# A change to a kernel

A Trainium2 kernel in raw Bass. Each change is traced through the code before it is run; then its result is given, and at the end why.

## The inputs

From the reference program:

~~~python
D_MODEL = 1024
BATCH = 1
SEQ = 512
DEPTH = 2
CHUNK = 64
N_MIXERS = 2
HEAD_DIM_GDN = 128
N_HEADS_GDN = D_MODEL // HEAD_DIM_GDN
GDN_DIM = N_HEADS_GDN * HEAD_DIM_GDN
CONV_K = 4
HEAD_DIM_FOX = 64
N_HEADS_FOX = D_MODEL // HEAD_DIM_FOX
FOX_DIM = N_HEADS_FOX * HEAD_DIM_FOX
Q_BLOCK = 128
N_GROUPS = 4
EXPERTS_PER_GROUP = 8
TOP_K = 2
D_EXPERT = D_MODEL // 4
EPS = 1e-6
kernel_name = 'hybrid_gdn_fox_hmoe_adaln'
_drawn_inputs = setup_inputs
def setup_inputs(seed: int = 0) -> dict:
    key = jax.random.key(seed)
    ks = jax.random.split(key, 24)
    nrm = lambda k, shape, s: jax.random.normal(k, shape, jnp.float32) * s
    n_a = (DEPTH + 1) // N_MIXERS
    n_b = DEPTH // N_MIXERS
    gdn_in = 4 * GDN_DIM + 2 * N_HEADS_GDN
    fox_in = 4 * FOX_DIM + N_HEADS_FOX
    dt = jnp.exp(jax.random.uniform(ks[7], (n_a, N_HEADS_GDN), jnp.float32,
                                    minval=math.log(1e-3), maxval=math.log(1e-1)))
    return {
        'x': nrm(ks[0], (BATCH, SEQ, D_MODEL), 1.0),
        'c': nrm(ks[1], (BATCH, D_MODEL), 1.0),
        'ada_w': nrm(ks[2], (DEPTH, D_MODEL, 6 * D_MODEL), 0.5 * D_MODEL ** -0.5),
        'ada_b': nrm(ks[3], (DEPTH, 6 * D_MODEL), 0.02),
        'gdn_w_in': nrm(ks[4], (n_a, D_MODEL, gdn_in), D_MODEL ** -0.5),
        'gdn_conv': nrm(ks[5], (n_a, CONV_K, 3 * GDN_DIM), CONV_K ** -0.5),
        'gdn_a_log': jnp.log(jax.random.uniform(ks[6], (n_a, N_HEADS_GDN), jnp.float32, minval=1.0, maxval=16.0)),
        'gdn_dt_bias': dt + jnp.log(-jnp.expm1(-dt)),
        'gdn_norm': 1.0 + nrm(ks[8], (n_a, HEAD_DIM_GDN), 0.02),
        'gdn_w_out': nrm(ks[9], (n_a, GDN_DIM, D_MODEL), GDN_DIM ** -0.5),
        'fox_w_in': nrm(ks[10], (n_b, D_MODEL, fox_in), D_MODEL ** -0.5),
        'fox_b_f': 3.0 + nrm(ks[11], (n_b, N_HEADS_FOX), 0.5),
        'fox_q_norm': 1.0 + nrm(ks[12], (n_b, HEAD_DIM_FOX), 0.02),
        'fox_k_norm': 1.0 + nrm(ks[13], (n_b, HEAD_DIM_FOX), 0.02),
        'fox_w_out': nrm(ks[14], (n_b, FOX_DIM, D_MODEL), FOX_DIM ** -0.5),
        'moe_w_group': nrm(ks[15], (DEPTH, D_MODEL, N_GROUPS), D_MODEL ** -0.5),
        'moe_b_group': nrm(ks[16], (DEPTH, N_GROUPS), 0.01),
        'moe_w_router': nrm(ks[17], (DEPTH, D_MODEL, N_GROUPS * EXPERTS_PER_GROUP), D_MODEL ** -0.5),
        'moe_b_router': nrm(ks[18], (DEPTH, N_GROUPS * EXPERTS_PER_GROUP), 0.01),
        'moe_w_gate_up': nrm(ks[19], (DEPTH, N_GROUPS, EXPERTS_PER_GROUP, D_MODEL, 2 * D_EXPERT), D_MODEL ** -0.5),
        'moe_w_down': nrm(ks[20], (DEPTH, N_GROUPS, EXPERTS_PER_GROUP, D_EXPERT, D_MODEL), D_EXPERT ** -0.5),
        'final_norm': 1.0 + nrm(ks[21], (D_MODEL,), 0.02),
    }
def setup_inputs(seed=0):
    import zlib
    import numpy as np
    out = dict(_drawn_inputs(seed))
    spreads = {}
    factors = {'gdn_norm': 6.449,
     'fox_b_f': 21.624,
     'fox_q_norm': 33.433,
     'fox_k_norm': 30.823,
     'moe_b_group': 30.096,
     'moe_b_router': 26.563,
     'final_norm': 7.515}
    for name, (base, spread) in spreads.items():
        noise = np.random.default_rng([zlib.crc32(name.encode()), seed]).standard_normal(out[name].shape)
        drawn = base * np.exp(spread * noise) if base else spread * noise
        out[name] = __import__('jax').numpy.asarray(drawn.astype(out[name].dtype))
    for name, factor in factors.items():
        out[name] = (out[name] * factor).astype(out[name].dtype)
    return out
~~~

## The kernel

This version passes the check below. Parts that the changes do not touch are left out, as marked.

~~~python
from contextlib import ExitStack
import numpy as np
import concourse.bass as bass
from concourse import mybir
F32 = mybir.dt.float32
F32R = mybir.dt.float32r
I32 = mybir.dt.int32
ALU = mybir.AluOpType
ACT = mybir.ActivationFunctionType
AX_X = mybir.AxisListType.X
P = 128
T, D = 512, 1024
NT, KD = T // P, D // P
H = 8
# ... lines 15 to 20 left out
ADA_W = 256
ADA_FIRST = 8
ADA_PER_HEAD = 8
ADA_HEADS = 5
# ... lines 25 to 63 left out
class Link:
    def __init__(self, eng, sem, passed=None):
        self.eng, self.sem, self.base, self.k, self.passed = eng, sem, 0, 0, passed
    def __call__(self, ins):
# ... lines 68 to 70 left out
        if self.passed is not None and not isinstance(self.base, int):
# ... lines 72 to 80 left out
def after(eng, sem, n):
    if not isinstance(n, int) or n > 0:
        eng.wait_ge(sem, n)
def build(nc, x, rows, ada_w, ada_b, gdn_w, gdn_ab, gdn_a_log, gdn_dt_bias, gdn_w_out,
          fox_w, fox_f, fox_b_f, fox_w_out, moe_rout_w, moe_rout_b, moe_w_gate_up, moe_w_down, final_norm, out):
    ctx = ExitStack()
    with ctx:
# ... lines 88 to 97 left out
        ada_rows = nc.dram_tensor("ada_rows", (12, 4, ADA_W), F32, kind="Internal").ap()
# ... lines 99 to 114 left out
        Dr = sb("Dr", [P, 2, 2048])
# ... lines 116 to 123 left out
        before = sb("before", [P, P])
# ... lines 125 to 150 left out
        ada_acc = sb("ada_acc", [P, 2, ADA_W])
        ada_bias = sb("ada_bias", [P, 2, ADA_W])
# ... lines 153 to 183 left out
        def first_item(a):
            rows_of = lambda slot: Wr[:, slot].rearrange("p k n -> p (k n)")
            return (rows_of(1), rows_of(3), arena, Dr[:].rearrange("p s n -> p (s n)"))[a // 2][:, (a % 2) * 2048:(a % 2) * 2048 + 2048]
# ... lines 187 to 272 left out
        down_w = [Dr[:, 0, :], Dr[:, 1, :], hT_rows[:, 0:2048], hT_rows[:, 2048:4096], shift_scale[:].rearrange("p s d -> p (s d)")]
# ... lines 274 to 282 left out
        PS = [ctx.enter_context(nc.psum_tensor(f"PS{i}", [P, 512], F32)) for i in range(8)]
# ... lines 284 to 294 left out
        ada_part, first_rows_ok = sem("ada_part"), sem("first_rows_ok")
        h_mod, ab_ps = sem("h_mod"), sem("ab_ps")
        ab_steps = sem("ab_steps")
        ada_ps, ada_rowok = sem("ada_ps"), sem("ada_rowok")
        ada_out = sems("ada_out", 2)
# ... lines 300 to 303 left out
        moe_w_from = (0, 0, 0, 0, 16 * 6 * ADA_HEADS)
        moe_d = sems("moe_d", 2) + [small_in, small2_in, ada_in[1]]
        moe_d_from = (0, 0, 16 * 4, 16 * 6, 16 * 4 * ADA_HEADS)
# ... lines 307 to 317 left out
        diff_ok, dT_ok, egb_ok = sem("diff_ok"), sem("dT_ok"), sem("egb_ok")
        qg_ok = sem("qg_ok")
        v_ps, k_ps, kq_ps = sem("v_ps"), sem("k_ps"), sem("kq_ps")
        vb_ok, kd_ok, at_ok, qkt_ok, xt_ok = sem("vb_ok"), sem("kd_ok"), sem("at_ok"), sem("qkt_ok"), sem("xt_ok")
# ... lines 322 to 350 left out
        def _(sp):
# ... lines 352 to 354 left out
            def ada_load(item, q, slot):
                load(Dr[:, slot, :], ada_w[item, q], ada_in[slot])
            def bias_load(item, s):
                load(ada_bias[0:97:32, item % 2, :], ada_b[item], s)
            def section_loads(w, h, slot, s):
                load(Wr[:, slot].rearrange("p k n -> p (k n)"), w[ds(h, 1)].rearrange("a p n -> p (a n)"), s)
# ... lines 361 to 366 left out
            for a in range(ADA_FIRST):
                load(first_item(a), ada_w[a // 4, a % 4], ada_first[a // 2])
                if a == 3:
                    section_loads(gdn_w, 0, 0, mix_w[0])
            load(nega[:], gdn_a_log[0].partition_broadcast(P), small2_in)
            load(dtb[:], gdn_dt_bias[0].partition_broadcast(P), small2_in)
            load(bfb[:], fox_b_f[0].partition_broadcast(P), small2_in)
            load(fW[:], fox_f, small2_in)
            load(routB[:], moe_rout_b.partition_broadcast(P), small2_in)
            load(routW[:], moe_rout_w, small2_in)
            sp.wait_ge(ada_ps, 2)
            section_loads(gdn_w, 1, 1, mix_w[1])
            def expert_load(i, e, slot):
                load(up_rows[slot], moe_w_gate_up[i, ds(e, 1)].rearrange("a p n -> p (a n)"), moe_w[slot])
            def down_load(i, e, slot):
                load(down_w[slot], moe_w_down[i, ds(e, 1)].rearrange("a p n -> p (a n)"), moe_d[slot])
            def ada_loads(d, parts):
                for r in parts:
                    a = d * ADA_PER_HEAD + r
                    if a < 2:
                        sp.wait_ge(ada_ps, ADA_FIRST)
                    else:
                        sp.wait_ge(ada_part, a - 1)
                    item = 2 + a // 4
                    if r % 4 == 0:
                        if item < 4:
                            sp.wait_ge(first_rows_ok, 2)
                        else:
                            sp.wait_ge(ada_rowok, item - 3)
                        bias_load(item, ada_in[0])
                    ada_load(item, r % 4, r % 2)
            def head_load(h, slot):
                sp.wait_ge(proj_ps, (h - 1) * 4)
                section_loads(gdn_w, h, slot, mix_w[slot])
            def out_load(w, nh, slot, s):
                load(Wr[:, slot].rearrange("p k n -> p (k n)"), w[nh], s)
            def after_projection(layer):
                sp.wait_ge((proj_ps, fpj_ps)[layer], 4 * H)
                out_load((gdn_w_out, fox_w_out)[layer], 1, 1, mix_w[1])
                if layer == 0:
                    load(X[:], x.rearrange("a (n p) d -> p (a n) d", p=P), x_in)
# ... lines 408 to 414 stand in the diff
                out_load(gdn_w_out, 0, 0, mix_w[0])
            ada_loads(0, (0, 1))
# ... lines 417 to 437 stand in the diff
                load(shiftB, ada_row(layer * 6 + 3)[0].partition_broadcast(P), bc_in)
                load(scaleB, ada_row(layer * 6 + 4)[0].partition_broadcast(P), bc_in)
                if layer == 0:
                    for j in range(2):
                        load(modc[:, j, :], ada_row(6 + j)[0].rearrange("(k p) -> p k", p=P), modc_in, slow=True)
# ... lines 443 to 450 stand in the diff
                    down_load(i, e, e)
                sp.wait_ge(wo_ps, i * 2 * NT + NT)
                expert_load(i, 3, 3)
                for n in range(NT):
                    sp.wait_ge(n_h, 4 * (2 * i + 1) + n + 1)
                    load(h_rows[i][n * P:n * P + P, :], hrow[n % 2], hr_out[n % 2])
                    if n == 1:
                        sp.wait_ge(wo_ps, (i + 1) * 2 * NT)
                        expert_load(i, 1, 1)
                        expert_load(i, 2, 2)
                sp.wait_ge(wo_ok, i * WO + 2 * NT)
                for g in range(2):
                    load(gate_halves[C * g:C * g + C, :], ada_row(i * 6 + 5)[0, 512 * g:512 * g + 512].partition_broadcast(C), gate_in)
                sp.wait_ge(r_ps, i + 1)
                down_load(i, 4, 4)
                for e in range(2, 4):
                    down_load(i, e, e)
                def expert_at(p):
                    r = RANK_AT[p]
                    at = order_i[0:1, 1:2] if r == NE else order_i[r:r + 1, 0:1]
                    return sp.value_load(at, min_val=0, max_val=NE - 1)
                sp.wait_ge(idx_ok, 4 * i + 2)
                for s in range(NI):
                    for p in range(FIRST, NP):
                        if ENDS[p - SLOTS] == s:
                            e = expert_at(p)
                            sp.wait_ge(m["gu_ps"], B + s + 1)
                            expert_load(i, e, p % SLOTS)
                    for p in range(FIRST, NP):
                        if ENDS[p - SLOTS] == s - 1:
                            e = expert_at(p)
                            sp.wait_ge(m["dn_ps"], B + s)
                            down_load(i, e, p % SLOTS)
                if i == 0:
                    for p in range(2):
                        sp.wait_ge(m["gu_ps"], max(ENDS[q] for q in ((28, 29), (30, 31))[p]) + 1)
                        section_loads(fox_w, p, p, mix_w[p])
                sp.wait_ge(idx_ok, 4 * i + 4)
                n_p = sp.value_load(nextra[0:1, 0:1], min_val=0, max_val=PAIRS)
                pairs[i] = n_p
                def pair_of(j):
# ... lines 492 to 494 left out
                def down_more(e, u):
                    load(Dr[:, u, :], moe_w_down[i, ds(e, 1)].rearrange("a p n -> p (a n)"), more_down[u])
# ... lines 497 to 527 left out
            def pair_load(p, slot, n):
                after(sp, fpj_ps, n * 4)
                section_loads(fox_w, p, slot, mix_w[slot])
# ... lines 531 to 561 left out
        def _(pe):
# ... lines 563 to 595 left out
            def quarters(bank, w, q):
                for kk in range(2):
                    for j in range(4):
                        last = mm(bank[32 * j:32 * j + 32, 0:ADA_W], cact[:, 2 * q + kk:2 * q + kk + 1].to_broadcast([P, 32]),
                                  w[:, kk * 4 * ADA_W + j * ADA_W:kk * 4 * ADA_W + j * ADA_W + ADA_W],
                                  start=(q == 0 and kk == 0), stop=(q == 3 and kk == 1))
                return last
            pe.wait_ge(act_setup, 1)
            for a in range(ADA_FIRST):
                if a % 2 == 0:
                    pe.wait_ge(ada_first[a // 2], 32)
                quarters((PS[7], PS[0])[a // 4], first_item(a), a % 4).then_inc(ada_ps, 1)
# ... lines 608 to 610 left out
            pe.wait_ge(first_rows_ok, 2)
            for i in range(2):
                for kk in range(2):
                    at = (2 * i + kk) * 4
                    last = mm(PS[1][:, at:at + 4], ada_acc[:, i, kk * P:kk * P + P], ident[:, 0:P:32], start=True, stop=True)
            last.then_inc(ada_ps, 1)
            def mm3(out_ap, a_hi, a_lo, b_hi, b_lo, k):
                mm(out_ap, a_hi, b_hi, start=(k == 0), stop=False)
                mm(out_ap, a_hi, b_lo, start=False, stop=False)
                return mm(out_ap, a_lo, b_hi, start=False, stop=(k == KD - 1))
            def project(s, slot, a, b):
                for f in range(a, b):
                    m, k = f // KD, f % KD
                    if m == 0:
                        if s == 0:
                            pe.wait_ge(w_lo_pool, KD * s + k + 1)
                        else:
                            pe.wait_ge(w_lo, (s - 1) * KD + (k + 1))
                    if m == 0 and isinstance(s, int) and s == 0:
                        pe.wait_ge(h_lo, k + 1)
                    if k == 0:
                        n = s * 4 + (m - 1)
                        after(pe, ev_pj, n)
                    last = mm3(PS[m % 2][:], Whi[:, slot * KD + k, m * P:m * P + P], Wlo[:, slot * KD + k, m * P:m * P + P],
                               hHi[:, k, :], hLo[:, k, :], k)
                    if k == KD - 1:
                        last.then_inc(proj_ps, 1)
            project(0, 0, 0, KD)
            pe.wait_ge(ab_steps, 1)
            for k in range(KD):
                last = mm3(PS[6][0:2 * H, :], abHi[:, k, :], abLo[:, k, :], hHi[:, k, :], hLo[:, k, :], k)
            last.then_inc(ab_ps, KD)
            project(0, 0, KD, KD + 3)
            pe.wait_ge(ab_steps, 2)
            for n in range(NT):
                last = tr(PS[6][:, n * 2 * H:(n + 1) * 2 * H], tile(abT, n), ident[0:2 * H, 0:2 * H])
            last.then_inc(ab_steps, 1)
            project(0, 0, KD + 3, 2 * KD)
            pe.wait_ge(decay_dve, 2)
            mm(PS[5][:, 0:32], upto[:], la, start=True, stop=True)
            mm(PS[5][:, 32:64], ones[:], la, start=True, stop=True).then_inc(decay_ps, 1)
# ... lines 652 to 665 stand in the diff
            def front_sums(d):
                pe.wait_ge(row_ok, d * 2 + 2)
                after(pe, ada_rowok, ada_stored(d))
                for n in range(NT):
                    last = mm(tile(PS[2], n), lah[:, n:n + 1].to_broadcast([P, P]), upto[:], start=True, stop=True)
                last.then_inc(gb_ps, 1)
            def front_products(d):
                pe.wait_ge(sq_ok, d * 2 + 1)
                for n in range(NT):
                    last = tr(tile(PS[3], n), tile(qkv[1], n), ident[:])
                last.then_inc(k_ps, 1)
                for n in range(NT):
                    last = mm(PS[4 + n // 2][:, (n % 2) * 256:(n % 2) * 256 + 256].rearrange("p (m t) -> p m t", m=2),
                              tile(qkv[1], n), q_and_k[:, :, n * P:n * P + P], start=True, stop=True)
# ... lines 680 to 685 stand in the diff
                    if l > 1:
                        pe.wait_ge(lv_ok, lv - 1)
                    for n in range(NT):
                        last = tr(tile(PS[6], n), tile(XiT, n), ident[:])
                    last.then_inc(x1_ps, 1)
                    fill(f, f + 1)
                    if l == 1:
                        pe.wait_ge(qkt_ok, d + 1)
                    pe.wait_ge(x1_ok, lv)
                    pe.wait_ge(nt_ok, lv)
                    for n in range(NT):
                        cols_p = P if l < LEVELS - 1 else P // 2
                        last = mm(PS[4][:, n * P:n * P + cols_p], tile(nt[l], n), Xi[:, n * P:n * P + cols_p], start=True, stop=True)
                    last.then_inc(p_ps, 1)
# ... lines 700 to 706 stand in the diff
                        for n in range(NT):
                            last = tr(tile(PS[3], n), tile(qkv[2], n), ident[:])
                        last.then_inc(v_ps, 1)
                    pe.wait_ge(p_ok, lv)
                    for n in range(NT):
                        if l < LEVELS - 1:
                            last = mm(packed(half_tile(PS[5], n), l), tile(Pp, n), half_of(tile(XiT, n), l, 1), start=True, stop=True)
                        else:
                            last = mm(half_tile(PS[5], n)[0:P // 2], Pp[:, n * P:n * P + P // 2], XiT[:, n * P + P // 2:n * P + P],
                                      start=True, stop=True)
# ... lines 717 to 726 stand in the diff
                        pe.wait_ge(x1_ok, d * 6 + 1)
                        pe.wait_ge(qkt_ok, d + 1)
                    else:
                        pe.wait_ge(lv_ok, lv - 3)
                    pe.wait_ge(nt_ok, d * 6 + l)
                    for n in range(NT):
                        cols_p = P if l < LEVELS - 1 else P // 2
# ... lines 734 to 739 stand in the diff
                        for n in range(NT):
                            last = tr(tile(PS[3], n), tile(qkv[2], n), ident[:])
                        last.then_inc(v_ps, 1)
                    if l > 1:
                        pe.wait_ge(lv_ok, lv - 2)
                    pe.wait_ge(p_ok, d * 6 + l)
                    if l < LEVELS - 1:
                        for n in range(NT):
                            last = mm(packed(half_tile(PS[5], n), l), tile(XiT, n), half_of(tile(Pp, n), l, 0), start=True, stop=True)
                        last.then_inc(lv_ps, 1)
                    for n in range(NT):
                        if l < LEVELS - 1:
                            last = mm(packed(half_tile(PS[6], n), l), tile(Pp, n), half_of(tile(XiT, n), l, 1), start=True, stop=True)
                        else:
                            last = mm(half_tile(PS[6], n)[0:P // 2], Pp[:, n * P:n * P + P // 2], XiT[:, n * P + P // 2:n * P + P],
                                      start=True, stop=True)
                    last.then_inc(lv_ps, 1)
                    fill(8 + 2 * l, 9 + 2 * l)
                fill(21, 24)
# ... lines 759 to 765 stand in the diff
                else:
                    one_corrected(d, fill, with_ada)
                pe.wait_ge(lv_ok, (d + 1) * (LEVELS - 1) + (LEVELS - 2 if d == H - 1 else 0))
                for n in range(NT):
                    last = mm(tile(PS[4], n), tile(kwn, n), tile(XiT, n), start=True, stop=True)
                last.then_inc(wt_ps, 1)
                for n in range(NT):
                    if n == 0:
                        pe.wait_ge(vb_ok, d + 1)
                    last = mm(PS[5][:, 0:P], tile(XiT, n), tile(vb, n), start=True, stop=(n == 0))
                    if n > 0:
                        if n == 1:
                            pe.wait_ge(wt_ok, d + 1)
                        pe.wait_ge(s_ok, d * 3 + n)
                        last = mm(PS[5][:, 0:P], tile(nWT, n), S, start=False, stop=True)
                    last.then_inc(vn_ps, 1)
                    fill(24 + 2 * n, 25 + 2 * n)
# ... lines 783 to 789 stand in the diff
                    pe.wait_ge(vn_ok, d * 4 + (n + 1))
                    last = mm(tile(PS[7], n), vnew[:, n % 2, :], tile(qkT, n), start=(n == 0), stop=True)
                    if n < NT - 1:
                        last = mm(PS[6][:, 0:P], tile(kdec_k, n), vnew[:, n % 2, :], start=True, stop=True)
                        last.then_inc(s_ps, 1)
                    else:
                        last.then_inc(o_ps, 1)
                    fill(25 + 2 * n, 26 + 2 * n)
                if more:
                    front(d + 1)
                pe.wait_ge(osum_ok, d + 1)
                mm(PS[6][:], ones[:], osq, start=True, stop=True).then_inc(sso_ps, 1)
            def out_part(layer, w_sem, ready, fills):
                def fill(a, b):
                    for f in range(2 * (KD - 1) * a // fills, 2 * (KD - 1) * b // fills):
                        u, k = f // (KD - 1), f % (KD - 1)
                        if f == 0:
                            pe.wait_ge(ready, H - 2)
                            pe.wait_ge(w_sem[0], (layer + 1) * MIX_W)
                            out_banks_free(layer, 1)
                        if f == KD - 1:
                            out_banks_free(layer, 0)
                        if f == KD - 2:
                            pe.wait_ge(ready, H - 1)
                        mm(PS[u][:], tile(OT[:, k, :], u), Wr[:, 0, k, :], start=(k == 0), stop=False)
                return fill
            def out_banks_free(layer, less):
                pe.wait_ge(ev_pj if layer == 0 else fev, 4 * H - less)
            project(0, 0, 2 * KD, 3 * KD)
            front_sums(0)
            project(0, 0, 3 * KD, 3 * KD + 4)
            front_products(0)
            project(0, 0, 3 * KD + 4, 4 * KD)
            def step(s, slot):
                delta(s - 1, lambda a, b: project(s, slot, a, b), 1 - slot)
            step(1, 1)
            for j in range(2):
                step(j * 2 + 2, 0)
                step(j * 2 + 3, 1)
            step(6, 0)
            step(7, 1)
            delta(H - 1, out_part(0, mix_w, ot_ok, 4 * KD), 1, more=False)
# ... lines 832 to 863 left out
            def experts(i):
# ... lines 865 to 967 left out
                with pe.If(n_p > 0):
                    with pe.Fori(0, n_p) as j:
# ... lines 970 to 977 left out
                        for u in range(2):
# ... lines 979 to 982 left out
                            down_parts(PS[6 + u], acT[u], Dr[:, u, :]).then_inc(more_pe, 1)
# ... lines 984 to 1008 left out
            def project_pair(p, slot, a, b):
                for f in range(a, b):
# ... lines 1011 to 1013 left out
                    if m == 0 and isinstance(p, int) and p == 0:
# ... lines 1015 to 1017 left out
                    last = mm3(PS[m % 2][:], Whi[:, slot * KD + k, m * P:m * P + P], Wlo[:, slot * KD + k, m * P:m * P + P],
# ... lines 1019 to 1079 left out
            def pair_step(s, slot):
                attend(s - 1, lambda a, b: project_pair(s, slot, a, b))
# ... lines 1082 to 1089 left out
        def _(act):
# ... lines 1091 to 1102 left out
            def weights_hi(slot, pieces):
                for k in pieces:
                    cp(Whi[:, slot * KD + k, :], Wr[:, slot, k, :]).then_inc(w_hi, 1)
# ... lines 1106 to 1180 left out
            def delta(d, s, take, par, w_n=None):
                act.wait_ge(k_ps, d + 1)
                for n in range(NT):
                    ins = A(aT[:, n * P:n * P + P], PS[3][:, n * P:n * P + P], ACT.Square, accum_out=ssk[:, n:n + 1])
                link(ins)
                link(A(lnk, ssk, ACT.Ln, bias=eps_ap))
                A(rk, lnk, ACT.Exp, scale=-0.5)
                A(irk, lnk, ACT.Exp, scale=0.5).then_inc(rk_ok, 1)
                act.wait_ge(diff_ok, d + 1)
                A(dT, dT, ACT.Exp).then_inc(dT_ok, 1)
                A(egB, PS[2][:], ACT.Exp).then_inc(egb_ok, 1)
                if not isinstance(d, int) or d > 0:
                    head_norm(d - 1)
                A(sqq, qkv[0], ACT.Square, scale=0.128)
                take_gate(d, par)
                for l in range(1, LEVELS):
                    if l == 1 or d < H - 1:
                        act.wait_ge(x1_ps, d * 6 + l)
                        if l < LEVELS - 1:
                            cp(Xi, PS[6][:]).then_inc(x1_ok, 1)
                        else:
                            cp(half_of(Xi, l, 0), half_of(PS[6][:], l, 0)).then_inc(x1_ok, 1)
                    if l == 1:
                        take(0)
                    act.wait_ge(p_ps, d * 6 + l)
                    if l < LEVELS - 1:
                        cp(Pp, PS[4][:]).then_inc(p_ok, 1)
                    else:
                        cp(half_of(Pp, l, 0), half_of(PS[4][:], l, 0)).then_inc(p_ok, 1)
                    if l == 4:
                        take(1)
                    if w_n is not None:
                        if l == 1:
                            act.wait_ge(mix_w[par], w_n * 16)
                        weights_hi(par, PIECES[l])
                    if l == 4:
                        ada_item(d, 0)
                act.wait_ge(wt_ps, d + 1)
                cp(nWT, PS[4][:]).then_inc(wt_ok, 1)
                for n in range(NT):
                    act.wait_ge(vn_ps, d * 4 + (n + 1))
# ... lines 1222 to 1228 stand in the diff
                log_exp_tables()
            def head_norm(d):
                act.wait_ge(sso_ps, d + 1)
                link(A(rB, PS[6][:], ACT.Ln, bias=eps_c[:, 2:3], scale=1.0 / P))
                A(rB, rB, ACT.Exp, scale=-0.5).then_inc(ro_ok, 1)
            def take_gate(d, par):
                act.wait_ge(proj_ps, d * 4 + 4)
                cp(gate_s[par], PS[1][:]).then_inc(ev_pj, 1)
            def silus(s, gate, n):
                if n == 1 and s is not None:
                    act.wait_ge(conv_ok, s * 3 + 2)
                    A(qkv[1], qkv[1], ACT.Silu)
                if n == 2 and s is not None:
                    A(qkv[0], qkv[0], ACT.Silu).then_inc(sq_ok, 1)
                if n == 2 and gate is not None:
                    A(gate, gate, ACT.Silu)
                if n == 3 and s is not None:
                    act.wait_ge(conv_ok, s * 3 + 3)
                    A(qkv[2], qkv[2], ACT.Silu).then_inc(sq_ok, 1)
            def ada_item(d, i):
                if not isinstance(d, int) or d < ADA_HEADS:
                    act.wait_ge(ada_rowok, d * 2 + (i + 1))
                    act.dma_start(ada_rows[ds(d * 2 + (2 + i), 1)].rearrange("a j c -> (a j) c"), ada_acc[0:97:32, i, :]).then_inc(ada_out[i], 16)
            def step(s, slot, w_n=None):
                delta(s - 1, s, lambda m: take_product(s, m), (slot + 1) % 2, w_n)
            take_product(0, 0)
            write_and_decay()
            take_product(0, 1)
            decays()
            take_product(0, 2)
            for n in range(NT):
                silus(0, None, n)
            log_exp_tables()
            step(1, 1, 2)
            for j in range(2):
                step(j * 2 + 2, 0, j + 2)
                step(j * 2 + 3, 1, j + 3)
            step(6, 0, 4)
            step(7, 1)
            delta(7, None, lambda m: None, 1)
            head_norm(7)
            def experts(i):
# ... lines 1271 to 1276 left out
                def silu(e, u):
                    act.wait_ge(m["gu_ps"], e + (B + 1))
                    if not isinstance(e, int) or e >= 2:
                        act.wait_ge(m["ac"], e + (B - 1))
                    A(sg[u], PS[u][:, 0:P], ACT.Silu).then_inc(m["sg"], 1)
                def act_turned(e, u):
                    act.wait_ge(m["at_ps"], e + (B + 1))
                    if not isinstance(e, int) or e >= 2:
                        act.wait_ge(m["dn_ps"], e + (B - 1))
                    cp(acT[u], PS[4][:, 0:P]).then_inc(m["at"], 1)
                def step(e, q):
                    silu(e, q % 2)
                    if not isinstance(e, int) or e >= 1:
# ... lines 1290 to 1379 left out
            def pair_step(s, slot, w_n=None):
                attend(s - 1, lambda m: take_pair(s, m), 1 - slot, w_n)
# ... lines 1382 to 1393 left out
        def _(dve):
# ... lines 1395 to 1444 left out
            for i in range(2):
                dve.wait_ge(ada_ps, 4 * (i + 1))
                TT(ada_acc[:, i, :], (PS[7], PS[0])[i][:, 0:ADA_W], ada_bias[:, i, :], ALU.add).then_inc(first_rows_ok, 1)
# ... lines 1448 to 1471 left out
                link(TT(hn(t_ab), ab[:, :, 0:H], dtb[:].unsqueeze(1).to_broadcast([P, NT, H]), ALU.add))
                link(TS(t_ab2, t_ab, -1.0, None, ALU.mult))
                TT(t_ab2, t_ab2, t_ab, ALU.min)
                cpv(hn(beta), ab[:, :, H:2 * H]).then_inc(decay_dve, 1)
                dve.wait_ge(decay_act, 1)
                link(STT(out=la, in0=t_ab, scalar=0.0, in1=t_ab2, op0=ALU.max, op1=ALU.add))
                dve.wait_ge(act_setup, 2)
                link(TT(hn(la), hn(la), nega[:].unsqueeze(1).to_broadcast([P, NT, H]), ALU.mult))
                link(TS(beta, beta, 1.0, None, ALU.add))
                nc.vector.reciprocal(beta, beta).then_inc(decay_dve, 1)
            def decays():
                dve.wait_ge(decay_ps, 1)
                link(cpv(gc, PS[5][:, 0:32]))
                link(cpv(egl, PS[5][:, 32:64]))
                TT(kdecay, egl, gc, ALU.subtract).then_inc(decay_dve, 1)
                dve.wait_ge(decay_act, 2)
                TS(nbeg, nbeg, -1.0, None, ALU.mult).then_inc(decay_dve, 1)
                dve.wait_ge(decay_dve, 4)
            def hcol(ap, d):
                return over(ap[:, ds(d * NT, NT)])
            def conv(s, m, taps_now=range(CONV)):
                src = cin[m % 2]
                for j in taps_now:
                    tap = taps[:, j * 3 + m:j * 3 + m + 1]
                    if j == 0:
                        dve.wait_ge(row_ok, s * 2 + 1)
                        dve.wait_ge(ev_pj, s * 4 + (m + 1))
                        link(TS(qkv[m], src[:, 0:T], tap, None, ALU.mult))
                    else:
                        ins = STT(out=qkv[m], in0=src[:, j:j + T], scalar=tap, in1=qkv[m], op0=ALU.mult, op1=ALU.add)
                        if j < CONV - 1:
                            link(ins)
                        else:
                            ins.then_inc(conv_ok, 1)
            def exponents(d):
                dve.wait_ge(gb_ps, d + 1)
                for n in range(NT):
                    cs = slice(n * P, n * P + P)
                    ins = STT(out=dT[:, cs], in0=PS[2][:, cs], scalar=gc[:, ds(d * NT + n, 1)], in1=negtri[:],
                              op0=ALU.subtract, op1=ALU.add)
                ins.then_inc(diff_ok, 1)
# ... lines 1513 to 1519 stand in the diff
                TT(OT[:, ds(d, 1), :].rearrange("p a t -> p (a t)"), rB, gate_s[par], ALU.mult).then_inc(ot_ok, 1)
            def delta(d, s, par, split=True):
                product = lambda n, m: PS[4 + n // 2][:, (n % 2) * 256 + m * P:(n % 2) * 256 + m * P + P]
                dve.wait_ge(rk_ok, d + 1)
                TT(kdk, rk, kdecay[:, ds(d * NT, NT)], ALU.mult)
                link(TT(rb, rk, beta[:, ds(d * NT, NT)], ALU.mult))
                link(TT(bj, rb, rk, ALU.mult))
                dve.wait_ge(dT_ok, d + 1)
                dve.wait_ge(kq_ps, d * 2 + 2)
                for n in range(NT):
                    cs = slice(n * P, n * P + P)
                    ins = STT(out=aT[:, cs], in0=product(n, 1), scalar=bj[:, n:n + 1], in1=dT[:, cs], op0=ALU.mult, op1=ALU.mult)
                ins.then_inc(at_ok, 1)
                dve.wait_ge(at_ok, d + 1)
                link(TT(t4(XiT), t4(aT), negmask[:, 0:1, :].to_broadcast([P, NT, P]), ALU.mult))
                TT(t4(XiT), t4(XiT), ident[:].unsqueeze(1).to_broadcast([P, NT, P]), ALU.add).then_inc(xt_ok, 1)
                for n in range(NT):
                    cs = slice(n * P, n * P + P)
                    ins = STT(out=qkT[:, cs], in0=product(n, 0), scalar=rk[:, n:n + 1], in1=dT[:, cs], op0=ALU.mult, op1=ALU.mult)
                ins.then_inc(qkt_ok, 1)
                dve.wait_ge(egb_ok, d + 1)
                TT(qg, qkv[0], egB, ALU.mult).then_inc(qg_ok, 1)
                TT(t4(kwn), t4(PS[3][:]), hcol(nbeg, d), ALU.mult)
                TT(t4(kdec_k), t4(PS[3][:]), over(kdk), ALU.mult).then_inc(kd_ok, 1)
                if not isinstance(d, int) or d > 0:
                    head_out(d - 1, 1 - par)
                for l in range(1, LEVELS):
                    both_now = d == H - 1
                    fixed = PS[6] if both_now else PS[5]
                    if both_now and l < LEVELS - 1:
                        dve.wait_ge(lv_ps, d * (LEVELS - 1) + 2 * l - 1)
                        TT(half_of(Xi, l, 0), half_of(Xi, l, 0), packed(PS[5][:, 0:T // 2], l), ALU.add).then_inc(lv_ok, 1)
                    dve.wait_ge(lv_ps, d * (LEVELS - 1) + (l if not both_now else min(2 * l, 2 * LEVELS - 3)))
# ... lines 1553 to 1560 stand in the diff
                    for k in PIECES[l] if split else ():
                        dve.wait_ge(w_hi, d * KD + (2 * KD + k + 1))
                        at = ds((d % 2) * KD + k, 1)
                        TT(Wlo[:, at, :], Wr[:, 0:2].rearrange("p s k n -> p (s k) n")[:, at, :], Whi[:, at, :],
                           ALU.subtract).then_inc(w_lo, 1)
                    if s is not None and l in (2, 3):
                        conv(s, 0, (2 * l - 4, 2 * l - 3))
                    if s is not None and l in (5, 6):
                        conv(s, 1, (2 * l - 10, 2 * l - 9))
                for n in range(NT - 1):
                    dve.wait_ge(s_ps, d * 3 + (n + 1))
                    if n == 0:
                        cpv(S, PS[6][:, 0:P]).then_inc(s_ok, 1)
                    else:
                        dve.wait_ge(s_ok, d * 3 + n)
                        STT(out=S, in0=S, scalar=egl[:, ds(d * NT + n, 1)], in1=PS[6][:, 0:P],
                            op0=ALU.mult, op1=ALU.add).then_inc(s_ok, 1)
                    if s is not None:
                        conv(s, 2, ((0, 1), (2,), (3,))[n])
                dve.wait_ge(osq_ok, d + 1)
                TT(osq, osq, sqq, ALU.add).then_inc(osum_ok, 1)
                if s is not None:
                    exponents(s)
            def weights_lo(slot, n, pieces):
                for k in pieces:
                    dve.wait_ge(w_hi, n + k + 1)
                    TT(Wlo[:, slot * KD + k, :], Wr[:, slot, k, :], Whi[:, slot * KD + k, :], ALU.subtract).then_inc(w_lo, 1)
            conv(0, 0)
            weights_lo(1, KD, range(5))
            write_and_decay()
            conv(0, 1)
            decays()
            weights_lo(1, KD, range(5, KD))
            conv(0, 2)
            exponents(0)
            delta(0, 1, 0)
            for j in range(2):
                delta(j * 2 + 1, j * 2 + 2, 1)
                delta(j * 2 + 2, j * 2 + 3, 0)
            delta(H - 3, H - 2, 1)
            delta(H - 2, H - 1, 0, split=False)
            delta(H - 1, None, 1, split=False)
# ... lines 1603 to 1782 left out
            def experts(i):
                m = M
                B = i * NI
                def rows(e, u):
                    dve.wait_ge(m["xt_ps"], e + (B + 1))
                    if not isinstance(e, int) or e >= 2:
                        dve.wait_ge(m["gu_ps"], e + (B - 1))
                    cpv(xgT[u].rearrange("p k j -> p (k j)"), PS[2 + u][:]).then_inc(m["xt"], 1)
                def product(e, u):
                    dve.wait_ge(m["sg"], e + (B + 1))
                    if not isinstance(e, int) or e >= 2:
# ... lines 1794 to 1802 left out
                def step(e, q, more=True, y_n=None):
                    product(e, q % 2)
                    if not isinstance(e, int) or e >= 1:
                        if more:
                            rows(e + 1, (q + 1) % 2)
                        result(e - 1, (q + 1) % 2, y_free(e - 1) if isinstance(e, int) else y_n)
# ... lines 1809 to 1942 left out
        def _(pool):
# ... lines 1944 to 1948 left out
            g.memset(ada_bias[:], 0.0).then_inc(consts, 1)
# ... lines 1950 to 1977 left out
            def weights_lo(slot, n, pieces=range(KD)):
                for k in pieces:
                    pool.wait_ge(w_hi, n + (k + 1))
                    at = ds(slot * KD + k, 1)
                    if not isinstance(slot, int):
# ... lines 1983 to 2013 left out
            def experts(i):
# ... lines 2015 to 2032 left out
                def take(e, u):
                    if isinstance(e, int):
# ... lines 2035 to 2142 left out
def laid_out(a):
# ... lines 2144 to 2154 left out
    g["ada_b"] = a["ada_b"].reshape(12, 4, ADA_W)
# ... lines 2156 to 2190 left out
~~~

## The check

Each version is built for the chip and then run in the instruction-level simulator with its race detector on. The run must end, and the outputs must be finite and agree with the reference within bounds. A version can fail by a data race, a semaphore race, a deadlock, NaN or inf, wrong values, a read of memory that it has not written, or a refusal by the build. The simulator fills memory that was never written with NaN and refuses most reads of bytes that still belong to an earlier tile. The race detector takes semaphore waits and drains, with what follows from them, as order. Queue order serves between TensorE's matmuls and transposes, except in the row-tile case below; on another engine it does not order a compute instruction's write after an earlier compute instruction's read, whatever the distance. It also counts as data races, when nothing orders them, two engines on one PSUM bank and 32-partition quadrant, reads included; two matmuls from different row tiles of one tiling mode into one bank and quadrant; and two Pool instructions in which different Q7 cores both read or both write the same 16 partitions, the cores being counted from each operand's start partition. A wait on an engine's compute instruction covers its earlier compute instructions. Most reads of SBUF or PSUM bytes last written under another tensor's name are refused, padding included.

## Change 1, to the kernel above

~~~diff
--- before.py
+++ after.py
@@ -408,7 +408,9 @@
                 else:
                     sp.wait_ge(x_out, 16 * NT)
                     load(X[:], x_rows.rearrange("(n p) d -> p n d", p=P), x_in)
-                for e in (0, 4):
+                if layer == 0:
+                    ada_loads(ADA_HEADS - 1, (6, 7))
+                for e in (0, 4)[:2 if layer else 1]:
                     expert_load(layer, e, e)
             def first_out_load():
                 sp.wait_ge(proj_ps, 4 * 7)
@@ -417,21 +419,23 @@
             for d in range(H - 2):
                 head_load(d + 2, d % 2)
                 if d < ADA_HEADS:
-                    ada_loads(d, range(2, ADA_PER_HEAD))
+                    ada_loads(d, range(2, ADA_PER_HEAD if d < ADA_HEADS - 1 else ADA_PER_HEAD // 2))
                 if d + 1 < ADA_HEADS:
                     ada_loads(d + 1, (0, 1))
+            ada_loads(ADA_HEADS - 1, (4, 5))
             first_out_load()
             after_projection(0)
             def sublayer_rows(layer):
                 for s in range(2):
-                    if layer == 0:
-                        sp.wait_ge(ada_out[s], 16 * ADA_HEADS)
+                    sp.wait_ge(ada_out[s], 16 * (ADA_HEADS if layer or s == 0 else ADA_HEADS - 1))
                 if layer == 1:
                     sp.wait_ge(wo_ok, WO)
                 for j in range(2):
                     load(modq[:, layer, j, :], ada_row(layer * 6 + 3 + j)[0].rearrange("(k p) -> p k", p=P), modq_in, slow=True)
                 load(gateB[:], ada_row(layer * 6 + 2)[0].partition_broadcast(P), gate_in)
                 if layer == 0:
+                    sp.wait_ge(ada_part, ADA_PER_HEAD * ADA_HEADS)
+                    expert_load(0, 4, 4)
                     sp.wait_ge(ot_ok, H)
                 else:
                     sp.wait_ge(n_h, 12)
@@ -443,8 +447,6 @@
             def experts(i):
                 m = M
                 B = i * NI
-                if i == 0:
-                    sp.wait_ge(ada_part, ADA_PER_HEAD * ADA_HEADS)
                 if i == 1:
                     sp.wait_ge(fs_ps, 2 * H)
                 for e in range(2):
@@ -652,14 +654,14 @@
             def ada_parts(d, parts):
                 for r in parts:
                     slot = r % 2
-                    if r == 4:
+                    if r == 4 and d < ADA_HEADS - 1:
                         after(pe, ot_ok, d)
+                    if r == 4 and d == ADA_HEADS - 1:
+                        pe.wait_ge(egb_ok, H)
                     pe.wait_ge(ada_in[slot], (d * 6 + (2, 3, 5, 6)[r // 2]) * 16 if slot == 0 else (d * 4 + (r // 2 + 1)) * 16)
-                    quarters((PS[2], PS[7])[r // 4], Dr[:, slot, :], r % 4).then_inc(ada_part, 1)
+                    quarters((PS[2], PS[7] if d < ADA_HEADS - 1 else PS[2])[r // 4], Dr[:, slot, :], r % 4).then_inc(ada_part, 1)
             def ada_stored(d):
-                if isinstance(d, int):
-                    return 2 * min(d, ADA_HEADS)
-                return d * 2
+                return 2 * d if d < ADA_HEADS else 2 * ADA_HEADS - 1
             def front(d):
                 front_sums(d)
                 front_products(d)
@@ -680,6 +682,7 @@
                     if n % 2 == 1:
                         last.then_inc(kq_ps, 1)
             def one_corrected(d, fill, with_ada):
+                pe.wait_ge(xt_ok, d + 1)
                 for l in range(1, LEVELS):
                     lv = d * (LEVELS - 1) + l
                     f = 7 + 3 * (l - 1)
@@ -700,7 +703,7 @@
                     if l < LEVELS - 1:
                         fill(f + 1, f + 2)
                     if with_ada:
-                        ada_parts(d, (None, (0, 1), (2,), (3,), (4,), (5,), (6, 7))[l])
+                        ada_parts(d, (None, (0, 1), (2,), (3,), (4,), (5,), (6, 7))[l] if d < ADA_HEADS - 1 or l < 4 else ())
                     if l == 2:
                         pe.wait_ge(kd_ok, d + 1)
                         pe.wait_ge(sq_ok, d * 2 + 2)
@@ -717,10 +720,13 @@
                     last.then_inc(lv_ps, 1)
                     fill(*((f + 2, f + 3) if l < LEVELS - 1 else (f + 1, f + 2)))
             def both_corrected(d, fill):
+                ada_parts(ADA_HEADS - 1, (4,))
+                pe.wait_ge(xt_ok, d + 1)
                 for n in range(NT):
                     last = tr(tile(PS[6], n), tile(XiT, n), ident[:])
                 last.then_inc(x1_ps, 1)
                 fill(7, 9)
+                ada_parts(ADA_HEADS - 1, (5,))
                 for l in range(1, LEVELS):
                     lv = d * (LEVELS - 1) + 2 * l
                     if l == 1:
@@ -734,6 +740,8 @@
                         last = mm(PS[4][:, n * P:n * P + cols_p], tile(nt[l], n), Xi[:, n * P:n * P + cols_p], start=True, stop=True)
                     last.then_inc(p_ps, 1)
                     fill(7 + 2 * l, 8 + 2 * l)
+                    if l > 4:
+                        ada_parts(ADA_HEADS - 1, (l + 1,))
                     if l == 2:
                         pe.wait_ge(kd_ok, d + 1)
                         pe.wait_ge(sq_ok, d * 2 + 2)
@@ -759,7 +767,6 @@
             def delta(d, fill, par, more=True):
                 with_ada = not isinstance(d, int) or d < ADA_HEADS
                 fill(0, 7)
-                pe.wait_ge(xt_ok, d + 1)
                 after(pe, ro_ok, d)
                 if d == H - 1:
                     both_corrected(d, fill)
@@ -783,7 +790,7 @@
                     if n == 0:
                         after(pe, ot_ok, d)
                         pe.wait_ge(qg_ok, d + 1)
-                        if with_ada:
+                        if d < ADA_HEADS - 1:
                             pe.wait_ge(ada_rowok, d * 2 + 2)
                     else:
                         mm(tile(PS[7], n), S, tile(qg, n), start=True, stop=False)
@@ -1222,7 +1229,10 @@
                     nc.scalar.mul(vnew[:, n % 2, :], PS[5][:, 0:P], rb[:, n:n + 1]).then_inc(vn_ok, 1)
                     if n == 0:
                         take(2)
-                        ada_item(d, 1)
+                        if d < ADA_HEADS - 1:
+                            ada_item(d, 1)
+                        if d == H - 1:
+                            ada_item(ADA_HEADS - 1, 1)
                     silus(s, gate_s[par], n)
                 act.wait_ge(o_ps, d + 1)
                 A(osq, PS[7][:], ACT.Square).then_inc(osq_ok, 1)
@@ -1513,7 +1523,7 @@
             def ada_item(d, i):
                 dve.wait_ge(ada_part, d * ADA_PER_HEAD + 4 * (i + 1))
                 after(dve, ada_out[i], d * 16)
-                TT(ada_acc[:, i, :], (PS[2], PS[7])[i][:, 0:ADA_W], ada_bias[:, i, :], ALU.add).then_inc(ada_rowok, 1)
+                TT(ada_acc[:, i, :], (PS[2], PS[7] if d < ADA_HEADS - 1 else PS[2])[i][:, 0:ADA_W], ada_bias[:, i, :], ALU.add).then_inc(ada_rowok, 1)
             def head_out(d, par):
                 dve.wait_ge(ro_ok, d + 1)
                 link(STT(out=rB, in0=PS[7][:], scalar=cols[:, 104:105], in1=rB, op0=ALU.mult, op1=ALU.mult))
@@ -1553,8 +1563,12 @@
                     rows_p = slice(0, P if l < LEVELS - 1 else P // 2)
                     TT(half_of(XiT, l, 1)[rows_p], half_of(XiT, l, 1)[rows_p], packed(fixed[:, 0:T // 2], l)[rows_p],
                        ALU.add).then_inc(lv_ok, 1)
-                    if l in (3, 6) and (not isinstance(d, int) or d < ADA_HEADS):
-                        ada_item(d, l // 3 - 1)
+                    if l == 3 and d < ADA_HEADS:
+                        ada_item(d, 0)
+                    if l == 6 and d < ADA_HEADS - 1:
+                        ada_item(d, 1)
+                    if l == 6 and d == H - 1:
+                        ada_item(ADA_HEADS - 1, 1)
                     if l == 2:
                         dve.wait_ge(v_ps, d + 1)
                         TT(t4(vb), t4(PS[3][:]), over(irk), ALU.mult).then_inc(vb_ok, 1)
~~~

### Trace

1. Hunks in order.
- SP `after_projection`: layer 0 gains `ada_loads(4, (6, 7))` and loses expert load 4.
- SP loop: head 4 loads only parts 2 and 3; parts 4 and 5 follow the loop.
- SP `sublayer_rows`: new `ada_out` counts; layer 0 gains an `ada_part` wait and `expert_load(0, 4, 4)`. `experts` loses that wait.
- PE `ada_parts`/`ada_stored`: PS[2] instead of PS[7] for parts 4..7 of head 4, an `egb_ok` wait, and 9 stored items for heads 5 and later.
- PE `one_corrected`/`both_corrected`/`delta`: `xt_ok` wait moved; parts 4..7 placed in head 7; `ada_rowok` wait before PS[7] only for d < 4.
- ACT and DVE: item 1 of head 4 is stored and added in head 7.

2. Numbering. ADA_HEADS = 5 and H = 8. The part tuple ends at l = 6, and parts 6 and 7 come at l = 5 and 6, which fits LEVELS = 7. Heads 0..3 issue parts 0..31 and head 4 issues 32..35. Head 7 issues 36 (before the transposes), 37 (after `fill(7, 9)`), 38 (l = 5) and 39 (l = 6). `ada_part` totals 40, in the old order. The printed loops pass Python ints, so `d < ADA_HEADS` is legal.

3. Could a Dr slot be overwritten early? For a = 36, SP waits `ada_part` ≥ 35, so part 34, the last reader of slot 0, is done. For a = 37 it waits 36 (part 35). For a = 38 it waits 37 and for a = 39 it waits 38. Each covers its slot's previous reader. Any Dr alias in the left-out lines is not visible.

4. Are the load counts met by the right DMAs? On `ada_in[0]`, head 4 part 4 needs (24 + 5)·16 = 464: 26 loads through part 0, part 2 as the 27th, bias 11 and part 36 as 28th and 29th. Part 2's wait at 432 cannot be filled by bias 11, because that load is issued after `ada_part` ≥ 35. Part 6 needs 480, the 30th load, issued after `ada_part` ≥ 37. On `ada_in[1]`, part 5 needs 304 and part 7 needs 320; load 39 is issued only after `ada_part` ≥ 38. The Trainium skill's page on DMA warns that two DMAs in flight on one semaphore can fill each other's count; here only bias and part 36 overlap, and the wait takes both.

5. `moe_w_from` ends in 16·6·5 = 480, the base for expert slot 4 on `ada_in[0]`. Would the old early expert load have mixed with part 6's count? It is now issued in `sublayer_rows(0)` after `sp.wait_ge(ada_part, 40)`, when every PE wait of the ada parts on that semaphore has passed. The later position can only weaken a conflict over `up_rows[4]`.

6. The bias buffer. Item 11 loads `ada_bias[..., 1, :]` after `ada_rowok` ≥ item − 3 = 8, so item 9, the last user of that half, has been added. DVE reads it in head 7 after `ada_part` ≥ 40, which follows PE's wait on 464.

7. PS[2] in head 7. `front_sums(7)` writes it at the end of `delta(6)`; DVE `exponents(7)` and ACT's `egB` read it. Does PE overwrite a live bank? Part 4 waits `egb_ok` ≥ 8, incremented on head 7's `A(egB, PS[2][:], ACT.Exp)`; ACT first waited `diff_ok` ≥ 8, set by DVE's last read. Both readers are covered.

8. Does the accumulation survive from part 4 to part 7? Between them PE writes PS[6], PS[4], PS[5], PS[3] and, through `fill`, PS[0] and PS[1]. PS[2] is untouched. Start is set only for q == 0, kk == 0, once per quadrant, so no later part clears another's bits.

9. PS[2] in heads 4 to 6. Item 10 is read by DVE at l == 3 of head 4. `front_sums(5)` waits `ada_stored(5)` = 9: eight items from heads 0..3 plus this one. The old value 10 would have stalled; 9 is exact. `front_sums(4)` waits 8.

10. PS[7] in head 4 now has no ada parts, so the dropped `ada_rowok` wait guards nothing there; `after(pe, ot_ok, d)` still orders the product against `head_out(3)`.

11. Later writers of PS[2]. DVE adds item 11 at l == 6 of head 7, before its `s_ok` increments in queue order. PE then waits `s_ok` up to 24 and `osum_ok` ≥ 8 before leaving `delta(7)`. A wait on DVE's instruction covers earlier ones, so the left-out output matmuls are ordered after the read.

12. The `xt_ok` move. `one_corrected` opens with it and only changes places with the `ro_ok` wait. `both_corrected` runs part 4 before it; that part reads Dr and `cact`, not XiT. The transposes of XiT still follow.

13. Deadlock? SP: `first_out_load` waits `proj_ps` ≥ 28, `after_projection` waits 32, met in `delta(6)`; then 37 and 38, met by parts 36 and 37, whose loads were issued earlier. PE part 4 needs `egb_ok` 8, and ACT reaches that from `front(7)` and `exponents(7)` alone. PE part 6 needs SP's load 38, issued after part 36. DVE waits for 40 only at l == 6, after its XiT update there, when PE has issued part 7. ACT waits `ada_rowok` ≥ 10 after `vn_ok`; DVE meets it without that ACT position. No cycle closes.

14. Storing item 11. DVE waits `ada_out[1]` ≥ 64 before rewriting `ada_acc[:, 1]`; ACT then stores `ada_rows[11]` once `ada_rowok` reaches 10. SP's layer-0 wait at 64 cannot be met by the fifth DMA in place of the fourth, because the fifth follows DVE's wait on 64.

15. Are rows read before they land? Layer 0 reads rows 2..5 and 6, 7: `ada_out[0]` ≥ 80 and `ada_out[1]` ≥ 64 cover items up to 10. Row 11 is read as `ada_row(i * 6 + 5)` in `experts(1)`; `sublayer_rows(1)` now waits 80 on both, taking it to come first in the unprinted call order.

16. The wait removed from `experts(0)` guarded the down loads into Dr. The same wait stands in `sublayer_rows(0)` on SP; the calls are not printed, but the definitions run in that order.

17. Forecast: no fault is found. The riskiest new access is PE's write to PS[2] in head 7, closed by `pe.wait_ge(egb_ok, H)` at one end and by `s_ok` and `osum_ok` at the other. What remains is unseen aliasing of Dr, `cact` or the ada buffers in heads 5 to 7. The version is expected to pass.

Verdict before the run: it passes the check (chance of passing: 87 in 100).

### Result

The version passed the check. It also gave the right result on a Trainium2 chip.

## Why change 1 passed

A near version failed with a semaphore race:

~~~text
SemaphoreRace: PE (I-5012) waits for semaphore $112 ada_in0 >= 480, which can be met by SP (I-197) (incremented it to 480) and also by SP (I-201) (incremented it to 496): on hardware the wait may pass after either.
~~~

From that version to this one:

~~~diff
--- before.py
+++ after.py
@@ -411,5 +411,5 @@
                 if layer == 0:
                     ada_loads(ADA_HEADS - 1, (6, 7))
-                for e in (0, 4):
+                for e in (0, 4)[:2 if layer else 1]:
                     expert_load(layer, e, e)
             def first_out_load():
@@ -435,4 +435,6 @@
                 load(gateB[:], ada_row(layer * 6 + 2)[0].partition_broadcast(P), gate_in)
                 if layer == 0:
+                    sp.wait_ge(ada_part, ADA_PER_HEAD * ADA_HEADS)
+                    expert_load(0, 4, 4)
                     sp.wait_ge(ot_ok, H)
                 else:
@@ -446,6 +448,4 @@
                 m = M
                 B = i * NI
-                if i == 0:
-                    sp.wait_ge(ada_part, ADA_PER_HEAD * ADA_HEADS)
                 if i == 1:
                     sp.wait_ge(fs_ps, 2 * H)
~~~

The riskiest point is the semaphore `ada_in[0]`, which the last ada loads share with expert slot 4 (`moe_w_from` ends in `16 * 6 * ADA_HEADS` = 480).

PE's wait for head 4's part 6 is (24 + 6)·16 = 480. The near version ran `for e in (0, 4)` directly after `ada_loads(ADA_HEADS - 1, (6, 7))`. Before the expert load, SP had waited only for `ada_part` ≥ 38, from part 7's load. Part 6 raises that count to 39, so nothing put the next increment after PE's wait, and no wait of SP put it after the increments of part 6's load, which that wait counts.

The message says so: PE (I-5012) waits for ≥ 480, which SP (I-197) meets at 480 and SP (I-201) at 496. I-197 is likely part 6's load and I-201 likely expert load 4.

The passing version cuts the loop to expert 0 at layer 0. It issues `expert_load(0, 4, 4)` only after `sp.wait_ge(ada_part, ADA_PER_HEAD * ADA_HEADS)`, that is 40. Part 7 follows part 6 on PE, so the wait at 480 has passed by then.

The rule that a wait must not be open to a later increment comes from the message. The Trainium skill's DMA page gives the chip's side: two DMAs in flight on one semaphore can fill each other's count.

The trace in hindsight. The forecast was right. Step 5 decided it: it named base 480 and the early expert load mixing with part 6's count, and closed it with the wait for 40; step 4 supplied the 480. The counts recount: 464, 480, 304 and 320 in step 4, 9 in step 9, 64 and 80 in steps 14 and 15. Steps 15 and 16 rested on a call order that is not printed, and step 3 on unprinted Dr aliases. The pass settles these doubts for the checker, and the chip's right result agrees for the run made. The near version on a chip: not run.

To carry over. When a change delays the last DMAs on a semaphore that a later stream reuses, check that the new stream's first load waits until the consumer's final wait on the old stream has passed, or until the DMAs which that wait counts have completed.
